# A change to a kernel

A Trainium2 kernel in Tile. Each change is traced through the code before it is run; then its result is given, and at the end why.

## The inputs

From the reference program:

~~~python
D_MODEL = 1024
BATCH = 1
SEQ = 256
DEPTH = 1
DEC_BATCH = 1
DEC_SEQ = 2048
PAST_LEN = 512
GRID_W = 64
N_HEADS = 4
HEAD_DIM = 64
V_DIM = 2 * HEAD_DIM
ATTN_WIDTH = N_HEADS * V_DIM
QK_WIDTH = N_HEADS * 2 * HEAD_DIM
N_FOUR_GROUPS = 4
FOUR_GROUP = 128
FOUR_WIDTH = N_FOUR_GROUPS * FOUR_GROUP
PROJ_WIDTH = 2 * QK_WIDTH + ATTN_WIDTH + FOUR_WIDTH
MIX_WIDTH = ATTN_WIDTH + FOUR_WIDTH
D_FF = 4 * D_MODEL
ROPE_BASE = 10000.0
ROPE_AXIS_DIM = HEAD_DIM // 2
Q_BLOCK = 128
EPS = 1e-6
kernel_name = "hybrid_diffattn_fnet_prefix_dit_step"
_drawn_inputs = setup_inputs
def setup_inputs(seed: int = 0) -> dict:
    key = jax.random.key(seed)
    ks = jax.random.split(key, 24)
    f32 = jnp.float32
    nrm = lambda k, shape, s: (jax.random.normal(k, shape, f32) * s)
    return {
        'x_prompt': nrm(ks[0], (BATCH, SEQ, D_MODEL), 1.0),
        'x_sample': nrm(ks[1], (DEC_BATCH, DEC_SEQ, D_MODEL), 1.0),
        'c': nrm(ks[2], (DEC_BATCH, D_MODEL), 1.0),
        'cache_k': nrm(ks[3], (DEC_BATCH, DEPTH, PAST_LEN, N_HEADS, 2, HEAD_DIM), 1.0),
        'cache_v': nrm(ks[4], (DEC_BATCH, DEPTH, PAST_LEN, N_HEADS, V_DIM), 1.0),
        'c_ctx': nrm(ks[5], (D_MODEL,), 1.0),
        'w_mod': nrm(ks[6], (DEPTH, D_MODEL, 6 * D_MODEL), 0.5 * D_MODEL ** -0.5),
        'b_mod': nrm(ks[7], (DEPTH, 6 * D_MODEL), 0.02),
        'norm1_g': 1.0 + nrm(ks[8], (DEPTH, D_MODEL), 0.02),
        'w_in': nrm(ks[9], (DEPTH, D_MODEL, PROJ_WIDTH), D_MODEL ** -0.5),
        'q_norm_g': 1.0 + nrm(ks[10], (DEPTH, HEAD_DIM), 0.02),
        'k_norm_g': 1.0 + nrm(ks[11], (DEPTH, HEAD_DIM), 0.02),
        'lambda_q1': nrm(ks[12], (DEPTH, HEAD_DIM), 0.1),
        'lambda_k1': nrm(ks[13], (DEPTH, HEAD_DIM), 0.1),
        'lambda_q2': nrm(ks[14], (DEPTH, HEAD_DIM), 0.1),
        'lambda_k2': nrm(ks[15], (DEPTH, HEAD_DIM), 0.1),
        'subln_g': 1.0 + nrm(ks[16], (DEPTH, V_DIM), 0.02),
        'w_four': nrm(ks[17], (DEPTH, N_FOUR_GROUPS, FOUR_GROUP, FOUR_GROUP), FOUR_GROUP ** -0.5),
        'w_out': nrm(ks[18], (DEPTH, MIX_WIDTH, D_MODEL), MIX_WIDTH ** -0.5),
        'norm2_g': 1.0 + nrm(ks[19], (DEPTH, D_MODEL), 0.02),
        'w1': nrm(ks[20], (DEPTH, D_MODEL, D_FF), D_MODEL ** -0.5),
        'w2': nrm(ks[21], (DEPTH, D_FF, D_MODEL), D_FF ** -0.5),
    }
def setup_inputs(seed=0):
    import zlib
    import numpy as np
    out = dict(_drawn_inputs(seed))
    spreads = {}
    factors = {'cache_k': 4.783,
     'cache_v': 4.024,
     'norm1_g': 3.117,
     'q_norm_g': 8.0,
     'k_norm_g': 2.759,
     'lambda_q1': 8.0,
     'lambda_k1': 3.667,
     'lambda_q2': 64.0,
     'lambda_k2': 8.0,
     'subln_g': 23.943,
     'norm2_g': 6.17}
    for name, (base, spread) in spreads.items():
        noise = np.random.default_rng([zlib.crc32(name.encode()), seed]).standard_normal(out[name].shape)
        drawn = base * np.exp(spread * noise) if base else spread * noise
        out[name] = __import__('jax').numpy.asarray(drawn.astype(out[name].dtype))
    for name, factor in factors.items():
        out[name] = (out[name] * factor).astype(out[name].dtype)
    return out
~~~

## The kernel

This version passes the check below. Parts that the changes do not touch are left out, as marked.

~~~python
import math
from contextlib import ExitStack
import numpy as np
import concourse.bass as bass
import concourse.tile as tile
from concourse import mybir
from concourse.masks import make_identity
F32 = mybir.dt.float32
F32R = mybir.dt.float32r
AF = mybir.ActivationFunctionType
ALU = mybir.AluOpType
AX = mybir.AxisListType
PSUM = bass.MemoryType.PSUM
DRAM = bass.MemoryType.DRAM
P = 128
D = 1024
KD = D // P
# ... lines 18 to 22 left out
DFF = 4096
# ... lines 24 to 26 left out
TSTEP, AVS = 5.2, 6
FULL = (4, 14)
PSCALE = 512 / math.sqrt(256 * 128)
def f32(ap):
    return ap.bitcast(F32)
def body(tc, a, out):
    nc = tc.nc
    ctx = ExitStack()
    with ctx:
# ... lines 36 to 55 left out
        ident = cst("ident", [P, P])
# ... lines 57 to 61 left out
        modc = cst("modc", [P, 48, 2])
        scale1 = cst("scale1", [P, KD, 2])
        scale2 = cst("scale2", [P, KD, 2])
# ... lines 65 to 146 left out
        def mk_gate(pps, dst, c0, s, halves=(0, 1)):
            for hf in halves:
                pg = pps.tile([P, 512], F32, tag="pg", name=f"pg{c0}_{s}_{hf}", bufs=1)
                for j in range(4):
                    col = modc[:, c0 + hf * 4 + j, s:s + 1]
                    nc.tensor.matmul(pg[:, j * P:(j + 1) * P], col.to_broadcast([P, P]), ident, start=True, stop=True)
                nc.scalar.copy(dst[:, hf * 512:hf * 512 + 512], pg)
        def norm(pool, xt, nm, dst=None):
            junk = pool.tile([P, D], mybir.dt.bfloat16, tag="nsq", name=f"nsq{nm}", bufs=1)
# ... lines 156 to 158 left out
            rs = pool.tile([P, 1], F32, tag="nrs", name=f"nrs{nm}")
            pow_mhalf(rs, ss, 1)
            nc.vector.tensor_scalar_mul(xt if dst is None else dst, xt, rs)
        def mod_T(pool, pps, xn, scale, shift0, s, nm, bufs=1):
            hT = pool.tile([P, KD, P], F32, tag="hT", name=f"hT{nm}", bufs=bufs)
            for b in range(2):
                pt = pps.tile([P, 4, P], F32, tag="pt", name=f"pt{nm}_{b}")
# ... lines 166 to 168 left out
                for j in range(4):
                    k = b * 4 + j
                    nc.scalar.activation(hT[:, k, :], pt[:, j, :], AF.Identity,
                                         bias=modc[:, shift0 + k, s:s + 1], scale=scale[:, k, s:s + 1])
            return hT
        right = ExitStack()
        with ExitStack() as c1:
            p1 = c1.enter_context(tc.tile_pool(name="p1", bufs=2))
            wp = c1.enter_context(tc.tile_pool(name="p1w", bufs=1))
            pp = c1.enter_context(tc.tile_pool(name="p1p", bufs=2, space=PSUM))
            pps = c1.enter_context(tc.tile_pool(name="p0p", bufs=1, space=PSUM))
# ... lines 180 to 182 left out
            def t2r(nm):
                return po.tile([P, 512], F32R, tag="t2r", name=nm, bufs=6)
            X, HH, PJ, RS, QK = {}, {}, {}, {}, {}
# ... lines 186 to 203 left out
            def squares(i, m, single=False):
                if m == 0:
                    RS[i] = (p1.tile([P, 16], F32, tag="qss", name=f"qss{i}"), p1.tile([P, 16], F32, tag="qrs", name=f"qrs{i}"))
                ss, rs = RS[i]
                sq = t2(f"sq{i}_{m}")
                nc.scalar.activation(sq, PJ[i, m], AF.Square)
                nc.vector.tensor_reduce(ss[:, m * 8:m * 8 + 8], sq.rearrange("p (g d) -> p g d", d=64), axis=AX.X, op=ALU.add)
                c = slice(m * 8, m * 8 + 8) if single else slice(0, 16)
                if m == 1 or single:
                    nc.vector.tensor_scalar(ss[:, c], ss[:, c], 1.0 / 64, EPS, op0=ALU.mult, op1=ALU.add)
                    nc.gpsimd.tensor_tensor(rs[:, c], ss[:, c], mhalf[:, c], op=ALU.pow)
# ... lines 215 to 219 left out
            def qk_post(i, ms=(0, 1), dst=None):
# ... lines 221 to 224 left out
                rs = RS[i][1]
# ... lines 226 to 254 left out
            def head_T(src, nm):
                pt = pp.tile([P, 4, P], F32, tag="pt", name=f"pt{nm}")
# ... lines 257 to 259 left out
                ptf = pt.rearrange("p h t -> p (h t)")
# ... lines 261 to 344 left out
            with tc.manual_schedule():
                with tc.tile_pool(name="p0r", bufs=3) as rows, tc.tile_pool(name="p0m", bufs=KD - 3, side="right") as more:
# ... lines 347 to 356 left out
                    pt0 = [pp.tile([P, 4, P], F32, tag="pt", name=f"pta0_{b}") for b in range(2)]
# ... lines 358 to 375 left out
                with tc.tile_pool(name="p0h", bufs=6, reuse_waits="tile") as halves:
# ... lines 377 to 414 left out
                    pt1 = [pp.tile([P, 4, P], F32, tag="pt", name=f"pta1_{b}") for b in range(2)]
# ... lines 416 to 438 left out
                po = c1.enter_context(tc.tile_pool(name="p1o", bufs=2, reuse_waits="tile"))
# ... lines 440 to 449 left out
            wm, LAST = None, N1 - 1
# ... lines 451 to 557 left out
        with ExitStack() as c2:
            yp = c2.enter_context(tc.tile_pool(name="f_y", bufs=1, side="right", reuse_waits="tile"))
            ft = c2.enter_context(tc.tile_pool(name="f_t", bufs=2, reuse_waits="tile"))
            fw = c2.enter_context(tc.tile_pool(name="f_w", bufs=1, reuse_waits="tile"))
            pp = c2.enter_context(tc.tile_pool(name="f_p", bufs=2, space=PSUM, reuse_waits="tile"))
# ... lines 563 to 573 left out
            def pab(nm):
                return pp.tile([P, 512], F32, tag="ab", name=f"pab{nm}", bufs=5)
# ... lines 576 to 617 left out
            def even_odd(n, t):
                d, T = DD[n], n // P // 2
                ps = pp.tile([P, 512], F32, tag="y", name=f"rev{n}_{t}", bufs=3)
                nc.tensor.matmul(ps, jm, d[2 * T - 1 - t], start=True, stop=False)
                nc.tensor.matmul(ps, kn if t == 0 else k0, d[(2 * T - t) % (2 * T)], start=False, stop=True)
# ... lines 623 to 625 left out
                if t == 0:
                    V.tensor_copy(o[0:1, :], d[T][0:1, :])
# ... lines 628 to 633 left out
            def prep(n):
                for _ in range(min(n, len(PREP))):
                    fn, *args = PREP.pop(0)
                    fn(*args)
            def head_T2(m, pt):
                for h in range(H):
                    nc.tensor.transpose(pt[:, h * P:h * P + P], qko[m][:, h * P:h * P + P], ident)
                return [f32(x).rearrange("p (h t) -> p h t", h=H) for x in split(pt, f"qkT{LAST}_{m}")]
            with tc.manual_schedule():
                ptq = [pp.tile([P, 512], F32, tag="y", name=f"pt{LAST}_{m}", bufs=3) for m in range(2)]
# ... lines 644 to 646 left out
                jm, k0, kn = (fw.tile([P, P], F32, tag=x, name=x) for x in ("jm", "k0", "kn"))
                for t in (jm, k0, kn):
                    nc.gpsimd.memset(t, 0.0)
                nc.gpsimd.tensor_copy(jm[:, 1:P], ident[:, P - 1:0:-1])
                nc.gpsimd.tensor_copy(k0[:, 0:1], ident[:, 0:1])
                nc.gpsimd.tensor_scalar(kn[:, 0:1], ident[:, 0:1], -1.0, 0.0, op0=ALU.mult, op1=ALU.add)
# ... lines 653 to 667 left out
                A = [None] * 4
# ... lines 669 to 682 left out
                for nm in ("c256", "s256", "c1024", "s1024", "c512", "s512"):
                    MT[nm] = [dft(m, nm, t) for t, m in enumerate(mats[nm])]
# ... lines 685 to 690 left out
                for g in range(4):
                    B = ab(g, 1, [O[t] for t in range(4)], so, 512, "o")
# ... lines 693 to 702 left out
                for n, (ea, ma, eb, mb), w, p in (
# ... lines 704 to 707 left out
                    for g in range(4):
# ... lines 709 to 714 left out
                        if n == "e" and g == 0:
                            q_store(LAST, parts[1])
# ... lines 717 to 722 left out
        with ExitStack() as c3_:
            aks = [kv_even.enter_context(tc.tile_pool(name="a_ke", bufs=1, side="right", reuse_waits="tile")),
                   c3_.enter_context(tc.tile_pool(name="a_ko", bufs=1, side="right", reuse_waits="tile"))]
# ... lines 726 to 728 left out
            pS = c3_.enter_context(tc.tile_pool(name="a_ps", bufs=1, space=PSUM, reuse_waits="tile"))
# ... lines 730 to 756 left out
            class Group:
                def __init__(self, hd, g):
                    self.hd, self.g, self.nm = hd, g, f"{hd.nm}_{g}"
                    self.S, self.mx, self.sm, self.p0, self.p1, self.tot = {}, {}, {}, {}, {}, {}
                    self.pt, self.A = {}, {}
                    self.po = None
# ... lines 763 to 770 left out
                def bank(self, nm, tag):
                    if self.edge is not None:
                        self.edge += 1
                        tag = "pt" if self.edge % 7 > 4 else "S"
# ... lines 775 to 777 left out
                def fill(self, j, m, b):
# ... lines 779 to 784 left out
                    S = self.bank(f"S{self.nm}_{j}_{m}_{b}", "S")
# ... lines 786 to 793 left out
                def exp(self, j, m, b):
# ... lines 795 to 807 left out
                    nc.scalar.activation(dst, S, AF.Exp, bias=self.mx[j][:, m, 6:7], accum_out=self.sm[j][:, m, b:b + 1])
# ... lines 809 to 830 left out
                def tr(self, kb):
                    if not kb:
                        self.edge = -1 if self.last else None
                    pt = self.bank(f"pt{self.nm}_{kb}", "pt")
                    for t in range(2):
                        for j in range(2):
                            c = (t * 2 + j) * P
                            nc.tensor.transpose(pt[:, c:c + P], self.p0[j][:, (kb + t) * P:(kb + t + 1) * P], ident)
                    self.pt[kb] = pt
                def ah(self, kb):
                    full = kb in self.hd.vf
                    t = at.tile([P, 512], F32 if full else F32R, tag="af" if full else "ah", name=f"ah{self.nm}_{kb}", bufs=2 if full else 4)
                    nc.scalar.copy(t, self.pt[kb])
                    self.A[kb] = [t]
                def al(self, kb):
                    t = at.tile([P, 512], F32R, tag="al", name=f"al{self.nm}_{kb}", bufs=4)
                    nc.vector.tensor_sub(t, self.pt[kb], f32(self.A[kb][0]))
                    self.A[kb].append(t)
                def mul(self, kb):
                    if self.po is None:
                        self.po = pS.tile([P, 512], F32, tag="po", name=f"po{self.nm}")
                    A = self.A.pop(kb)
                    for t in range(2):
# ... lines 854 to 857 left out
                        if len(A) == 1:
                            nc.tensor.matmul(self.po[:, 0:256], self.hd.vf[kb][:, t, :], A[0][:, c], start=first, stop=last)
                        else:
                            mm3(self.po[:, 0:256], self.hd.V[:, kb + t, 0, :], self.hd.V[:, kb + t, 1, :], A[0][:, c], A[1][:, c], first, last)
                def o1(self):
                    self.oT = at.tile([P, 256], F32, tag="oT", name=f"oT{self.nm}")
                    nc.scalar.copy(self.oT, self.po[:, 0:256])
                def o2(self):
                    for j in range(2):
                        nc.tensor.transpose(self.po[:, 256 + j * P:256 + j * P + P], self.oT[:, j * P:j * P + P], ident)
                def o3(self):
                    self.o = at.tile([P, 256], F32, tag="o", name=f"o{self.nm}")
                    nc.vector.tensor_copy(self.o, self.po[:, 256:512])
                def o4(self):
                    osq = at.tile([P, P], F32, tag="osq", name=f"osq{self.nm}", bufs=1)
                    self.oss = at.tile([P, 4], F32, tag="oss", name=f"oss{self.nm}")
                    for j in range(2):
                        nc.scalar.activation(osq, self.o[:, j * P:j * P + P], AF.Square, accum_out=self.oss[:, j:j + 1])
# ... lines 876 to 883 left out
            class Prompt(Group):
# ... lines 885 to 887 left out
                def scores(self, j):
                    self.S[j] = self.bank(f"S{self.nm}_{j}", "pt")
# ... lines 890 to 896 left out
                def exp(self, j):
# ... lines 898 to 900 left out
                    for m, d in enumerate((self.p0[j], self.p1[j])):
                        nc.scalar.activation(d, S[:, m * 256:m * 256 + 256], AF.Exp, bias=self.tl[j][:, m:m + 1],
                                             accum_out=self.tl[j][:, 2 + m:3 + m])
# ... lines 904 to 910 left out
                def ah(self):
                    t = at.tile([P, 512], F32R, tag="ahp", name=f"ah{self.nm}", bufs=1)
                    nc.scalar.copy(t, self.pt[0])
                    self.A[0] = [t]
                def al(self):
                    t = at.tile([P, 512], F32R, tag="alp", name=f"al{self.nm}", bufs=1)
                    nc.vector.tensor_sub(t, self.pt[0], f32(self.A[0][0]))
                    self.A[0].append(t)
                def mul(self):
                    self.po = self.bank(f"po{self.nm}", "pt")
                    super().mul(0)
                def o2(self):
                    self.po = self.bank(f"oo{self.nm}", "pt")
                    super().o2()
            ev = []
            def add(t, fn, *args):
                ev.append((t, len(ev), fn, args))
            T = TSTEP
            u = T / 5.0
            def load_wout():
# ... lines 931 to 934 left out
                for n, k in ((0, 0), (0, 1), (1, 2), (1, 3), (2, 4), (2, 5), (2, 6), (2, 7)):
                    w = f32(ts[n])[:, k % 2 * D:k % 2 * D + D] if n < 2 else f32(ts[n])[:, (k - 4) * D:(k - 3) * D]
                    nc.sync.dma_start(w, wv[:, k, :])
                    WOUT.append(w)
            for h in range(H):
                hd, hp = Head(0, h), Head(1, h)
                base = h * 32 * T
                add(base - 18 * T + 0.7 if h else -3.04 * T, hd.load_k)
                add(base - 14 * T + 0.7 if h else 0.9 * T, hd.load_v)
                add(base - 13 * T + 0.7 if h else 0.91 * T, hp.load_k)
                add(base - 13 * T + 0.71 if h else 0.92 * T, hp.load_v)
                gp, r = Prompt(hp, 0), base + 10 * T
                add(r - 2 * T, gp.qload)
                for j in range(2):
                    for t, fn in ((5.25, gp.scores), (5.85, gp.rowmax), (6.33, gp.exp), (8.0, gp.combine)):
                        add(r + t * u, fn, j)
                    r += 2 * T
                for t, fn, *args in ((5.25, gp.tr, 0), (6.33, gp.ah), (6.95, gp.al), (15.25, gp.mul), (16.33, gp.o1),
                                     (25.25, gp.o2), (25.9, gp.o3), (27.32, gp.o4), (28.557, gp.o5), (29.0, gp.o6)):
                    add(r + t * u, fn, *args)
                for g in range(hd.ng):
                    gr = Group(hd, g)
                    add(base - 2 * T + 0.6 * u if base else -3.03 * T, gr.qload)
                    for st in range(4):
                        j, m = divmod(st, 2)
                        t0 = base + st * T
                        for b in range(hd.nbk):
                            add(t0 - T + (0.76 + 0.66 * b) * u, gr.fill, j, m, b)
                            add(t0 - T + (1.26 + 0.66 * b) * u, gr.rowmax, j, m, b)
# ... lines 964 to 968 left out
                    for q in range(4):
                        w = base + (AVS + q) * T
# ... lines 971 to 976 left out
                        for n, kb in enumerate(order):
# ... lines 978 to 981 left out
                            add(w + T + (3.9 + 0.01 * n) * u, gr.mul, kb)
                    w = base + (AVS + 5) * T + 1.0 * u
                    for t, fn in ((0, gr.o1), (0.4, gr.o2), (0.75, gr.o3), (2.32, gr.o4), (3.557, gr.o5), (4.0, gr.o6)):
                        add(w + t * u, fn)
                    base += 4 * T
            add(base - 16 * T, load_wout)
            with tc.manual_schedule():
                for _, _, fn, args in sorted(ev, key=lambda e: (e[0], e[1])):
                    fn(*args)
        ORDER = (1, 6, 2, 7, 5, 4, 3)
        NF = DFF // P // 2
        w1s = a["w1"][0].rearrange("(k p) f -> p k f", p=P)
        RAW, HR = {}, {}
        def bf(q):
            b, f = divmod(q, NF)
            return b, (NF - 1 - f if b % 2 else f)
        def raw(nm, src):
            t = ms1.tile([P, 512], F32, tag="raw", name=nm, bufs=8)
            nc.sync.dma_start(t.rearrange("p (k f) -> p k f", f=src.shape[-1]) if len(src.shape) == 3 else t, src)
            return t
        def w_load(q):
            RAW[q] = {}
            for n in range(2):
                c0 = n * (DFF // 2) + bf(q)[1] * P
                for m in range(2):
                    nm = f"a{n + 1}{m + 1}"
                    RAW[q][nm] = raw(f"{nm}_{q}", w1s[:, 4 * m:4 * m + 4, c0:c0 + P])
        def hr_load(nm, src):
            t = ms1.tile([P, 4, 384], F32, tag="hr", name=nm, bufs=3)
            nc.sync.dma_start(t, src)
            return t
        def h_load(b, p):
            HR[b, p] = hr_load(f"hr{b}_{p}", hop[p][b])
# ... lines 1015 to 1018 left out
        def op(nm, shared=True):
# ... lines 1020 to 1029 left out
        def t_prep(n):
# ... lines 1031 to 1033 left out
            hi, lo = op(f"T{n}", n % (16 + AHEAD) < OPB)
            nc.scalar.copy(hi, src)
            nc.vector.tensor_sub(lo, src, f32(hi))
            TO[n] = hi, lo
        def s_load(m):
            i, r = divmod(m, 12)
            b, c = divmod(r, 4)
            SR[m] = hr_load(f"sr{m}", sop[PO[i]][b][:, 4 * c:4 * c + 4, :])
        def s_prep(m):
            src = SR[m // 2][:, m % 2 * 2:m % 2 * 2 + 2, :]
            pool, bufs = (ms2s, 2) if m % 3 < 2 else (own["t6"], 1)
            hi, lo = (pool.tile([P, 2, 384], F32R, tag=f"s{x}", name=f"s{x}{m}", bufs=bufs) for x in "hl")
            nc.scalar.copy(hi, src)
            nc.vector.tensor_sub(lo, src, f32(hi))
# ... lines 1048 to 1054 stand in the diff
        ITEMS.append((NQ - 1, 3))
        def wset(q):
            return q - 1 if q and q % NF == 0 else q
        WO5, HO, LO = {}, {}, []
        LEFT = {1: "a11", 2: "a12", 3: "s4", 4: "a22", 5: "s1", 6: "s2", 7: "s3"}
        def w_cast(n):
            if n < len(ITEMS):
                q, p = wset(ITEMS[n][0]), ITEMS[n][1]
                if (q, p) not in WO5:
                    WO5[q, p] = op(f"W{q}_{p}")
                    nc.scalar.copy(WO5[q, p][0], RAW[q][LEFT[p]])
                    LO.append((q, p))
        def w_low():
            for q, p in LO:
                hi, lo = WO5[q, p]
                nc.vector.tensor_sub(lo, RAW[q][LEFT[p]], f32(hi))
            LO.clear()
# ... lines 1072 to 1077 left out
        def h_prep(b, p):
            src = HR.pop((b, p))
            pool = hpa if p in (1, 6) else hp
# ... lines 1081 to 1083 left out
                nc.scalar.copy(hi[:, c, :], t)
                nc.vector.tensor_sub(lo[:, c, :], t, f32(hi[:, c, :]))
            HO[b, p] = hi, lo
        def w_ahead():
            R = RAW[0]
            for n in (1, 2):
                R[f"s{n}"] = f32(ms2s.tile([P, 2, 384], F32R, tag="sl", name=f"wsa{n}", bufs=2)).rearrange("p a b -> p (a b)")[:, 0:512]
            nc.vector.tensor_add(R["s1"], R["a21"], R["a22"])
            nc.vector.tensor_sub(R["s2"], R["s1"], R["a11"])
            nc.vector.tensor_sub(R["a21"], R["a11"], R["a21"])
            R["s3"] = R["a21"]
        def mlp_ahead(part):
            if part == 0:
                for n in range(2):
# ... lines 1098 to 1110 stand in the diff
        fss = cst("fss", [P, 4])
        with ExitStack() as c4, ExitStack() as c4x, ExitStack() as c4w:
            t4 = c4.enter_context(tc.tile_pool(name="o_t", bufs=2, reuse_waits="tile"))
            wp = c4.enter_context(tc.tile_pool(name="o_w", bufs=1, reuse_waits="tile"))
            tx = c4x.enter_context(tc.tile_pool(name="o_x", bufs=2, reuse_waits="tile"))
            wp0 = c4w.enter_context(tc.tile_pool(name="o_w0", bufs=1, reuse_waits="tile"))
            pp = c4.enter_context(tc.tile_pool(name="o_p", bufs=2, space=PSUM, reuse_waits="tile"))
            g1 = [wp.tile([P, D], F32, tag=f"g1_{s}", name=f"g1_{s}") for s in range(2)]
            WO = [[[q.tile([P, 512], F32R, tag=f"wo{x}{hf}_{k}", name=f"wo{x}{hf}_{k}") for k in range(KD)] for x in "hl"]
                  for hf, q in ((0, wp0), (1, wp))]
            M, XT, XN, HT, PS = {}, {}, {}, {}, {}
            def w_split(hf):
                c = slice(hf * 512, hf * 512 + 512)
                wh, wl = WO[hf]
                for k in range(KD):
                    nc.scalar.copy(wh[k], WOUT[k][:, c])
                    nc.vector.tensor_sub(wl[k], WOUT[k][:, c], f32(wh[k]))
            def mix_load(i):
                src = a["x_prompt"][0][i * P:i * P + P] if i < 2 else a["x_sample"][0][i * P - NP:i * P - NP + P]
                if i == LAST:
                    XT[i] = [f32(ms2s.tile([P, 2, 384], F32R, tag="sh", name=f"xo{i}_{hf}", bufs=2)).rearrange("p a b -> p (a b)")[:, 0:512]
                             for hf in range(2)]
                    for hf in range(2):
                        nc.sync.dma_start(XT[i][hf], src[:, hf * 512:hf * 512 + 512])
                else:
                    XT[i] = tx.tile([P, D], F32, tag="x", name=f"xo{i}", bufs=3)
                    nc.sync.dma_start(XT[i], src)
                am = tx.tile([P, 512], F32, tag="am", name=f"am{i}")
                nc.sync.dma_start(am, att[i])
                mT = tx.tile([P, 8, P], F32, tag="mT", name=f"mT{i}")
                nc.sync.dma_start(mT[:, 4:8, :], four[:, i * P:i * P + P].rearrange("(k p) t -> p k t", p=P))
                M[i] = am, mT
            def mix(i):
                am, mT = M[i]
                pm = pp.tile([P, 4, P], F32, tag="pm", name=f"pmx{i}", bufs=1)
                for k in range(4):
                    nc.tensor.transpose(pm[:, k, :], am[:, k * P:k * P + P], ident)
                nc.scalar.activation(mT[:, 0:4, :], pm, AF.Copy, scale=cols[:, 96:97])
                mh = t4.tile([P, KD, P], F32R, tag="mh", name=f"mh{i}")
                ml = t4.tile([P, KD, P], F32R, tag="ml", name=f"ml{i}")
                nc.vector.tensor_copy(mh, mT)
                nc.vector.tensor_sub(ml, mT, f32(mh))
# ... lines 1153 to 1163 stand in the diff
                gt = t4.tile([P, 512], F32, tag="gt", name=f"gt{i}_{hf}")
                nc.vector.tensor_mul(gt, PS.pop((i, hf)), g1[s][:, hf * 512:hf * 512 + 512])
                nc.vector.tensor_add(x_half(i, hf), x_half(i, hf), gt)
            def x_store(i):
                if i == LAST:
                    for hf in range(2):
                        nc.sync.dma_start(xnew[i][:, hf * 512:hf * 512 + 512], XT[i][hf])
                else:
                    nc.sync.dma_start(xnew[i], XT[i])
            def x_norm(i):
                XN[i] = t4.tile([P, D], F32, tag="xn", name=f"xn{i}")
                norm(t4, XT[i], f"b{i}", XN[i])
            def finish(i):
                s = 1 if i < 2 else 0
                HT[i] = mod_T(t4, pp, XN.pop(i), scale2, 24, s, f"b{i}", bufs=4)
                t = i % NTH
                b, c = t // 3, slice(t % 3 * P, t % 3 * P + P)
                if i < NTH:
                    if t == NTH - 1:
                        for p, k in ((1, 0), (2, 4)):
                            nc.sync.dma_start(hop[p][b][:, :, c], HT[i][:, k:k + 4, :])
                    return
                ha, hb = HT.pop(t), HT.pop(i)
                b11, b21, b12, b22 = ha[:, 0:4, :], ha[:, 4:8, :], hb[:, 0:4, :], hb[:, 4:8, :]
                T = [t4.tile([P, 4, P], F32, tag="ht", name=f"ht{n}_{t}", bufs=6) for n in range(4)]
                nc.gpsimd.tensor_sub(T[0], b12, b11)
                nc.gpsimd.tensor_sub(T[1], b22, T[0])
                nc.gpsimd.tensor_sub(T[2], b22, b12)
                nc.gpsimd.tensor_sub(T[3], T[1], b21)
                for p, src in ((1, b11), (6, T[1]), (2, b21), (7, T[2]), (5, T[0]), (4, T[3]), (3, b22)):
# ... lines 1194 to 1222 stand in the diff
                        c4x.close()
# ... lines 1224 to 1248 stand in the diff
            pp = c5.enter_context(tc.tile_pool(name="m_p", bufs=2, space=PSUM, reuse_waits="tile"))
            PSB, U, G = {}, {}, {}
            def w_add(q, n):
                R = RAW[q]
                x, y, f = (("a21", "a22", nc.vector.tensor_add), ("s1", "a11", nc.vector.tensor_sub),
                           ("a11", "a21", nc.vector.tensor_sub), ("a12", "s2", nc.vector.tensor_sub))[n]
                t = t5.tile([P, 512], F32, tag=f"ws{n}", name=f"ws{n}_{q}", bufs=1)
                f(t, R[x], R[y])
                R[f"s{n + 1}"] = t
            TS = {}
            def ts_load(k):
                TS[k] = ms1.tile([P, 4, 384], F32, tag="hr", name=f"ts{k}", bufs=3).rearrange("p a b -> p (a b)").rearrange("p (n c) -> p n c", n=3)
                nc.sync.dma_start(TS[k][:, 0:2, :], w2s[:, 0, k, :].rearrange("p (n c) -> p n c", n=2))
                nc.sync.dma_start(TS[k][:, 2, :], w2s[:, 1, k, 512:1024])
# ... lines 1263 to 1267 left out
            def mms(q, p):
                b = q // NF
                bank = {1: "A", 2: "A", 6: "B", 7: "B", 5: "C", 3: "C", 4: "D"}[p]
                first = p in (1, 6, 5, 4)
                if first:
                    PSB[q, bank] = pp.tile([P, 384], F32, tag=f"p{bank}", name=f"p{bank}{q}")
                ps = PSB[q, bank]
                (wh, wl), (hh, hl) = WO5[wset(q), p], HO[b, p]
# ... lines 1276 to 1282 left out
            def squares():
                for q, nm, z in SQ:
                    g = t5.tile([P, 384], F32, tag=f"g{nm}", name=f"g{nm}_{q}")
                    nc.scalar.activation(g, z, AF.Relu)
                    nc.scalar.activation(g, g, AF.Square)
                    G[q, nm] = g
                SQ.clear()
            def post(q, p, ps):
                def new(nm):
                    U[q, nm] = t5.tile([P, 384], F32, tag=f"u{nm}", name=f"u{nm}_{q}")
                    return U[q, nm]
                if p == 1:
                    nc.scalar.copy(new("s"), ps)
                elif p == 6:
                    nc.vector.tensor_add(new("2"), ps, U[q, "s"])
                elif p == 2:
                    SQ.append((q, "11", ps))
                elif p == 7:
                    nc.vector.tensor_add(new("3"), ps, U[q, "s"])
                else:
                    z = new("z")
                    if p == 4:
                        nc.vector.tensor_sub(z, U[q, "3"], ps)
                    else:
                        nc.vector.tensor_add(z, ps, U[q, "3" if p == 5 else "2"])
                    SQ.append((q, {5: "22", 4: "21", 3: "12"}[p], z))
            def g_add(q, n):
                g11, g12, g21, g22 = (G[q, x] for x in ("11", "12", "21", "22"))
                t = t5.tile([P, 384], F32, tag="gs", name=f"gs{n}_{q}", bufs=4)
                if n == 0:
                    nc.gpsimd.tensor_add(t, g12, g22)
                elif n == 1:
                    nc.gpsimd.tensor_sub(t, G[q, 0], g11)
                elif n == 2:
                    nc.gpsimd.tensor_sub(t, g11, g12)
                else:
                    nc.gpsimd.tensor_sub(t, g21, G[q, 1])
                G[q, n] = t
            def g_stores(q, n):
                b, fp = bf(q)
# ... lines 1323 to 1393 stand in the diff
                        nxt = (q % NF - NF, p)
                        if nxt in ((-3, 5), (-3, 4), (-2, 1)):
                            h_load(b + 1, {5: 1, 4: 6, 1: 2}[p])
                        if nxt in ((-2, 2), (-2, 5)):
                            h_halves(b + 1, *{2: (7, "h"), 5: (5, "l")}[p])
                        if nxt in ((-1, 1), (-1, 6)):
                            h_load(b + 1, {1: 4, 6: 3}[p])
                    if q in TSETS and p == 6:
                        ts_load(TSETS.index(q))
                    if q - 1 in TSETS and p == 1:
                        ts_sum(TSETS.index(q - 1))
                    if q - 1 in TSETS and p == 7:
                        k = TSETS.index(q - 1)
                        nc.sync.dma_start(tsum[k], TS.pop(k))
                    if q and p in (2, 7, 5, 4):
                        if p == 2:
                            squares()
# ... lines 1411 to 1415 left out
                    if q == NQ - 1 and p == 7:
# ... lines 1417 to 1420 left out
                    if q == NQ - 1 and p == 4:
# ... lines 1422 to 1425 left out
                squares()
                s_prep(1)
                g_stores(NQ - 2, 1)
                g_stores(NQ - 1, 0)
                for n in range(4):
                    g_add(NQ - 1, n)
                g_stores(NQ - 1, 1)
        with ExitStack() as c6:
            wk = own["wk"] = c6.enter_context(tc.tile_pool(name="y_w", bufs=2, reuse_waits="tile"))
            t6 = own["t6"] = c6.enter_context(tc.tile_pool(name="y_t", bufs=2, reuse_waits="tile"))
            pp = c6.enter_context(tc.tile_pool(name="y_p", bufs=2, space=PSUM, reuse_waits="tile"))
            g2 = [wk.tile([P, D], F32, tag=f"g2_{s}", name=f"g2_{s}", bufs=1) for s in range(2)]
            UU, U3, X, ST = {}, {}, {}, []
            def target(p, t):
                return {2: (t, 0), 5: (t + NTH, 1), 3: (t, 1), 4: (t + NTH, 0)}.get(p)
# ... lines 1441 to 1446 left out
            def y_post(i, b, j, ps):
# ... lines 1448 to 1466 left out
                tt, hf = target(p, t)
                s = 1 if tt < 2 else 0
                nc.vector.tensor_mul(c, c, g2[s][:, hf * 512:hf * 512 + 512])
                nc.vector.tensor_add(c, c, X[j])
                dst = out[0][0][tt * P:tt * P + P] if s else out[1][0][tt * P - NP:tt * P - NP + P]
                ST.append((dst[:, hf * 512:hf * 512 + 512], c))
# ... lines 1473 to 1477 left out
            for i in range(7):
                for k in range(16):
# ... lines 1480 to 1483 left out
                    elif k < AHEAD:
# ... lines 1485 to 1487 left out
            with tc.manual_schedule():
                pend, NM, loaded, KS = None, 7 * 24, 4, []
                for i in range(7):
                    for b in range(3):
                        ps = [pp.tile([P, 512], F32, tag="ps", name=f"ps{i}_{b}_{j}", bufs=6) for j in range(3)]
                        for k in range(16):
                            n, m = i * 16 + k, (i * 3 + b) * 8 + k // 2
                            for x in PREP.get((i, b, k), ()):
                                while loaded < 112 and loaded <= x + BLOCKS.get(PO[loaded // 16], 3):
# ... lines 1497 to 1517 left out
                            if i == 0 and b == 1 and k in (2, 6, 10, 14):
                                s, hf = divmod(k // 4, 2)
                                mk_gate(pp, g2[s], 40, s, (hf,))
# ... lines 1521 to 1537 left out
def _consts():
# ... lines 1539 to 1549 left out
    def odd(n, rows, scale):
# ... lines 1551 to 1554 left out
        return c * scale, s * scale
# ... lines 1556 to 1561 left out
    def part(v):
        b = v.astype(np.float32).view(np.uint32)
        return ((b + 0x7ff + ((b >> 12) & 1)) & np.uint32(0xfffff000)).view(np.float32)
    for n in ("2048", "1024", "512", "256"):
        for x in "cs":
            v = k[x + n]
            k[x + n] = np.stack([part(v), part(v - part(v))], 1)
# ... lines 1569 to 1572 left out
_OUTS = [(1, NP, D), (1, NS, D), (NP, 512), (NP, 512)]
def _build(nc, inputs):
# ... lines 1575 to 1581 left out
    outs = [nc.dram_tensor(f"out_{i}", s, F32, kind="ExternalOutput").ap() for i, s in enumerate(_OUTS)]
# ... lines 1583 to 1593 left out
~~~

## The check

Each version is built for the chip and then run in the instruction-level simulator with its race detector on. The run must end, and the outputs must be finite and agree with the reference within bounds. A version can fail by a data race, a semaphore race, a deadlock, NaN or inf, wrong values, a read of memory that it has not written, or a refusal by the build. The simulator fills memory that was never written with NaN and refuses most reads of bytes that still belong to an earlier tile. Tile gives a tile its slot at its first write; tiles of one tag take their slots in the order in which the code first writes them, while other ready work may be reordered; a deadlock over slots is found when the kernel is built. The race detector takes semaphore waits and drains, with what follows from them, as order. Queue order serves between TensorE's matmuls and transposes, except in the row-tile case below; on another engine it does not order a compute instruction's write after an earlier compute instruction's read, whatever the distance. It also counts as data races, when nothing orders them, two engines on one PSUM bank and 32-partition quadrant, reads included; two matmuls from different row tiles of one tiling mode into one bank and quadrant; and two Pool instructions in which different Q7 cores both read or both write the same 16 partitions, the cores being counted from each operand's start partition. A wait on an engine's compute instruction covers its earlier compute instructions. Most reads of SBUF or PSUM bytes last written under another tensor's name are refused, padding included.

## Change 1, to the kernel above

~~~diff
--- before.py
+++ after.py
@@ -1048,7 +1048,7 @@
             SO[m] = hi, lo
         LEAD = 4
         NQ = 3 * NF
-        TSETS = [b * NF + q for b, q0, w in ((0, 3, 5), (1, 1, 6), (2, 1, 5)) for q in range(q0, q0 + 2 * w, 2)]
+        TSETS = [b * NF + q for b, q0, w in ((0, 4, 5), (1, 1, 6), (2, 1, 5)) for q in range(q0, q0 + 2 * w, 2)]
         ITEMS = []
         for q in range(NQ):
             ITEMS += [(q, 1), (q, 6)] + ([(q - 1, 3)] if q else []) + [(q, 2), (q, 7), (q, 5), (q, 4)]
@@ -1098,13 +1098,16 @@
                     h_prep(0, ORDER[n])
                     w_cast(n)
                     w_low()
-                w_cast(2)
-                w_low()
-            else:
+            elif part == 1:
                 for n in range(2):
                     h_load(0, ORDER[n + 3])
+                w_cast(2)
                 w_cast(3)
+            else:
                 w_low()
+                R = RAW[0]
+                nc.vector.tensor_sub(R["a12"], R["a12"], R["s2"])
+                R["s4"] = R["a12"]
         NTH = NT // P // 2
         seq = [i + s * NTH for i in range(NTH) for s in range(2)]
         LAST = seq[-1]
@@ -1153,11 +1156,13 @@
                 M[i] = mh, ml
             def x_half(i, hf):
                 return XT[i][hf] if i == LAST else XT[i][:, hf * 512:hf * 512 + 512]
-            def out_mm(i, hf):
+            def out_mm(i, hf, k0=0, k1=KD):
                 mh, ml = M[i]
-                po = PS[i, hf] = pp.tile([P, 512], F32, tag="po", name=f"po4_{i}_{hf}", bufs=3)
+                if not k0:
+                    PS[i, hf] = pp.tile([P, 512], F32, tag="po", name=f"po4_{i}_{hf}", bufs=3)
+                po = PS[i, hf]
                 wh, wl = WO[hf]
-                for k in range(KD):
+                for k in range(k0, k1):
                     mm3(po, mh[:, k, :], ml[:, k, :], wh[k], wl[k], k == 0, k == KD - 1)
             def out_post(i, hf):
                 s = 1 if i < 2 else 0
@@ -1194,29 +1199,42 @@
                     nc.sync.dma_start(hop[p][b][:, :, c], src)
             with tc.manual_schedule():
                 N4 = len(seq)
-                mix_load(seq[0])
-                mix_load(seq[1])
+                s0, s1, s2 = seq[:3]
+                mix_load(s0)
+                mix_load(s1)
+                mix(s0)
                 w_split(0)
-                mix(seq[0])
-                out_mm(seq[0], 0)
-                mk_gate(pp, g1[1], 16, 1)
-                mix(seq[1])
+                out_mm(s0, 0, 0, 4)
+                mix(s1)
+                out_mm(s0, 0, 4)
+                mk_gate(pp, g1[1], 16, 1, (0,))
                 w_split(1)
                 kv_even.close()
                 ms1 = ctx.enter_context(tc.tile_pool(name="m_s1", bufs=2, side="right"))
                 ms2s = ctx.enter_context(tc.tile_pool(name="m_s2s", bufs=2, side="right", reuse_waits="tile"))
-                mix_load(seq[2])
-                out_mm(seq[1], 0)
-                mk_gate(pp, g1[0], 16, 0)
-                out_post(seq[0], 0)
-                out_mm(seq[0], 1)
-                out_post(seq[1], 0)
-                for n, i in enumerate(seq):
-                    if n > 1:
-                        out_mm(i, 0)
-                    if n and n + 1 < N4:
+                mix_load(s2)
+                out_mm(s1, 0)
+                mk_gate(pp, g1[0], 16, 0, (0,))
+                out_post(s0, 0)
+                out_mm(s0, 1)
+                mk_gate(pp, g1[1], 16, 1, (1,))
+                out_post(s1, 0)
+                mix(s2)
+                out_post(s0, 1)
+                x_store(s0)
+                x_norm(s0)
+                mix_load(seq[3])
+                out_mm(s1, 1)
+                mk_gate(pp, g1[0], 16, 0, (1,))
+                out_post(s1, 1)
+                x_store(s1)
+                x_norm(s1)
+                finish(s0)
+                for n, i in enumerate(seq[2:], 2):
+                    out_mm(i, 0)
+                    if n < N4 - 1:
                         mix(seq[n + 1])
-                    if 0 < n < N4 - 2:
+                    if n < N4 - 2:
                         mix_load(seq[n + 2])
                     if n == N4 - 1:
                         c4w.close()
@@ -1224,25 +1242,26 @@
                         ms2 = ctx.enter_context(tc.tile_pool(name="m_s2", bufs=2, side="right", reuse_waits="tile"))
                         c5r = ExitStack()
                         hpa = c5r.enter_context(tc.tile_pool(name="m_ha", bufs=1, side="right", reuse_waits="tile"))
+                    out_post(i, 0)
+                    if n == N4 - 1:
                         mlp_ahead(0)
-                    if n > 1:
-                        out_post(i, 0)
-                    if n:
-                        finish(seq[n - 1])
-                        out_mm(i, 1)
+                    finish(seq[n - 1])
+                    out_mm(i, 1)
                     if n == N4 - 1:
                         mlp_ahead(1)
                     out_post(i, 1)
+                    if n == N4 - 1:
+                        mlp_ahead(2)
                     x_store(i)
                     if n < N4 - 1:
                         x_norm(i)
-                    if n == N4 - 4:
+                    if n == N4 - 7:
                         w_load(0)
-                        for p in ORDER[:3]:
-                            h_load(0, p)
-                        w_load(1)
+                    if n in (N4 - 6, N4 - 5, N4 - 4):
+                        h_load(0, ORDER[n - N4 + 6])
                     if n == N4 - 3:
                         w_ahead()
+                        w_load(1)
         with c5r, ExitStack() as c5:
             hp = c5.enter_context(tc.tile_pool(name="m_h", bufs=1, reuse_waits="tile"))
             t5 = c5.enter_context(tc.tile_pool(name="m_t", bufs=2, reuse_waits="tile"))
@@ -1323,71 +1342,82 @@
                 for p, x in (((1, "11"), (4, "22"), (2, "21")) if n == 0 else ((5, 0), (6, 1), (7, 2), (3, 3))):
                     nc.sync.dma_start(sop[p][b][:, fp, :], G[q, x])
             FIN = {}
+            def flat(nm):
+                return ms1.tile([P, 4, 384], F32, tag="hr", name=nm, bufs=3).rearrange("p a b -> p (a b)")
             def fin_norm():
                 rs = fss[:, 3:4]
+                xn = FIN["x"] = flat("xnf")
                 for hf in range(2):
-                    junk = t5.tile([P, 384], F32, tag="gs", name=f"nsqf{hf}", bufs=4).bitcast(mybir.dt.bfloat16)[:, 0:512]
-                    nc.scalar.activation(junk, XT[LAST][hf], AF.Square, accum_out=fss[:, hf:hf + 1])
+                    nc.scalar.activation(xn[:, hf * 512:hf * 512 + 512], XT[LAST][hf], AF.Square, accum_out=fss[:, hf:hf + 1])
                 nc.vector.tensor_add(fss[:, 2:3], fss[:, 0:1], fss[:, 1:2])
                 nc.vector.tensor_scalar(fss[:, 2:3], fss[:, 2:3], 1.0 / D, EPS, op0=ALU.mult, op1=ALU.add)
                 pow_mhalf(rs, fss[:, 2:3], 1)
-                xn = f32(hp.tile([P, 4, 384], F32R, tag="mhh3", name="xnf")).rearrange("p a b -> p (a b)")
+            def fin_scale():
                 for hf in range(2):
-                    nc.vector.tensor_scalar_mul(xn[:, hf * 512:hf * 512 + 512], XT[LAST][hf], rs)
-                FIN["x"] = xn
-            def flat(nm):
-                return ms1.tile([P, 4, 384], F32, tag="hr", name=nm, bufs=3).rearrange("p a b -> p (a b)")
-            def fin_T():
-                h = FIN["h"] = flat("hf")[:, 0:1024].rearrange("p (k t) -> p k t", t=P)
-                for n, (bank, k0, k1) in enumerate((("C", 0, 3), ("D", 3, 6), ("D", 6, 8))):
-                    pt = pp.tile([P, 384], F32, tag=f"p{bank}", name=f"ptf{n}")
-                    for k in range(k0, k1):
-                        nc.tensor.transpose(pt[:, (k - k0) * P:(k - k0 + 1) * P], FIN["x"][:, k * P:(k + 1) * P], ident)
-                    for k in range(k0, k1):
-                        nc.scalar.activation(h[:, k, :], pt[:, (k - k0) * P:(k - k0 + 1) * P], AF.Identity,
-                                             bias=modc[:, 24 + k, 0:1], scale=scale2[:, k, 0:1])
+                    nc.vector.tensor_scalar_mul(FIN["x"][:, hf * 512:hf * 512 + 512], XT[LAST][hf], fss[:, 3:4])
+            def fin_T(n):
+                if n == 0:
+                    FIN["h"] = flat("hf")[:, 0:1024].rearrange("p (k t) -> p k t", t=P)
+                h = FIN["h"]
+                bank, k0, k1 = (("C", 0, 3), ("D", 3, 6), ("D", 6, 8))[n]
+                pt = pp.tile([P, 384], F32, tag=f"p{bank}", name=f"ptf{n}")
+                for k in range(k0, k1):
+                    nc.tensor.transpose(pt[:, (k - k0) * P:(k - k0 + 1) * P], FIN["x"][:, k * P:(k + 1) * P], ident)
+                for k in range(k0, k1):
+                    nc.scalar.activation(h[:, k, :], pt[:, (k - k0) * P:(k - k0 + 1) * P], AF.Identity,
+                                         bias=modc[:, 24 + k, 0:1], scale=scale2[:, k, 0:1])
             FC = slice(2 * P, 3 * P)
             def fin_load():
                 FIN["a"] = flat("haf")[:, 0:1024].rearrange("p (n k t) -> p n k t", n=2, t=P)
                 for n, p in enumerate((1, 2)):
                     nc.sync.dma_start(FIN["a"][:, n], hop[p][2][:, :, FC])
-            def fin_sums():
-                T = flat("tf").rearrange("p (n k t) -> p n k t", n=3, t=P)
+            def fin_sums(n):
                 b11, b21, b12, b22 = FIN["a"][:, 0], FIN["a"][:, 1], FIN["h"][:, 0:4, :], FIN["h"][:, 4:8, :]
-                nc.gpsimd.tensor_sub(T[:, 0], b12, b11)
-                nc.gpsimd.tensor_sub(T[:, 1], b22, T[:, 0])
-                nc.gpsimd.tensor_sub(b12, b22, b12)
-                nc.gpsimd.tensor_sub(T[:, 2], T[:, 1], b21)
-                FIN["t"] = ((5, T[:, 0]), (6, T[:, 1]), (7, b12), (4, T[:, 2]), (3, b22))
+                if n == 0:
+                    T = FIN["T"] = flat("tf").rearrange("p (n k t) -> p n k t", n=3, t=P)
+                    nc.vector.tensor_sub(T[:, 0], b12, b11)
+                    nc.vector.tensor_sub(T[:, 1], b22, T[:, 0])
+                else:
+                    T = FIN["T"]
+                    nc.vector.tensor_sub(b12, b22, b12)
+                    nc.vector.tensor_sub(T[:, 2], T[:, 1], b21)
+                    FIN["t"] = ((5, T[:, 0]), (6, T[:, 1]), (7, b12), (4, T[:, 2]), (3, b22))
             def fin_store():
                 for p, t in FIN["t"]:
                     nc.sync.dma_start(hop[p][2][:, :, FC], t)
-            FINISH = {1: (fin_norm,), 3: (fin_T,), 4: (fin_load,), 6: (fin_sums,), 7: (fin_store,)}
+            FINISH = {10: (fin_norm, ()), 12: (fin_scale, ()), 13: (fin_T, (0,)), 14: (fin_T, (1,)), 15: (fin_T, (2,)),
+                      16: (fin_load, ()), 19: (fin_sums, (0,)), 21: (fin_sums, (1,)), 22: (fin_store, ())}
+            CASTS = ((), (4,), (5,), (8, 6), (7,), (9,), (10, 11))
             with tc.manual_schedule():
-                w_cast(LEAD)
                 for n, (q, p) in enumerate(ITEMS):
                     b, last = q // NF, q % NF == NF - 1 and q // NF < 2
-                    w_low()
-                    w_cast(n + LEAD + 1)
-                    squares()
                     if n < 4:
                         h_prep(0, ORDER[n + 2])
-                        if n + 5 < 7:
+                        if n < 2:
                             h_load(0, ORDER[n + 5])
+                    w_low()
+                    for c in CASTS[n] if n < len(CASTS) else (n + LEAD + 1,):
+                        w_cast(c)
+                    squares()
                     ps = mms(q, p)
-                    for fn in FINISH.get(n, ()):
-                        fn()
+                    fn, args = FINISH.get(n, (None, ()))
+                    if fn:
+                        fn(*args)
                     if n == 5:
                         h_prep(0, 3)
+                    early = q == 0 and p == 6
+                    if early:
+                        post(q, p, ps)
                     nw = q + 1
-                    if p == 1 and wset(q) == q:
+                    if q and p == 1 and wset(q) == q:
                         w_add(q, 3)
                     if nw < NQ and wset(nw) == nw:
-                        for x in {6: (0, 1), 2: (2,)}.get(p, ()):
+                        for x in ({7: (0, 1), 5: (2,)} if q == 0 else {6: (0, 1), 2: (2,)}).get(p, ()):
                             w_add(nw, x)
-                    if p == 7 and q + 2 < NQ and wset(q + 2) == q + 2:
+                    if p == (7 if q else 5) and q + 2 < NQ and wset(q + 2) == q + 2:
                         w_load(q + 2)
-                    post(q, p, ps)
+                    if not early:
+                        post(q, p, ps)
                     if last:
                         h_prep(b + 1, p)
                     if b < 2:
~~~

### Trace

1. The diff, hunk by hunk.
 - `TSETS` block 0 starts at 4 instead of 3. This touches the `ts` users of tag `hr` (3 slots).
 - `mlp_ahead` gains a third part. W cast 2 moves, so does the low part of cast 3, and `a12` of set 0 becomes `s4` in place.
 - `out_mm` takes `k0, k1`. PSUM tag `po` has 3 bufs.
 - The prologue of the output stage is peeled by hand: `mk_gate` per half, `mix`, `mix_load`, `x_norm`, `finish(s0)`.
 - The loop runs from n = 2. `w_load(0)` moves to n = N4-7, the h loads are spread, and `w_load(1)` comes after `w_ahead`.
 - `fin_*` is split and moved to n = 10..22. `xnf` moves into `hr`, and the sums move to VectorE.
 - `CASTS` replaces the first seven trips of the cast lead. `w_add` and `w_load` move for q = 0, and `post(0, 6)` is early.

2. Indices. The cut at `LAST` and the 2304 rows give NTH = 9, N4 = 18 and seq = 0, 9, 1, 10, ... 8, 17. With NF = 16, `ITEMS` is: 0..5 = (0; 1,6,2,7,5,4); 6 (1,1), 7 (1,6), 8 (0,3), 9 (1,2), 10 (1,7), 11 (1,5), 12 (1,4); 13 (2,1), 14 (2,6), 15 (1,3), 16 (2,2), 18 (2,5), 19 (2,4); 21 (3,6), 28 (4,6).

3. `out_mm(s0, 0, 0, 4)` allocates because `not k0` holds, and runs k = 0..3 with first = (k == 0). `mix(s1)` then transposes into `pm`, a different bank, so the zero region of `po` keeps its bits. `out_mm(s0, 0, 4)` takes `PS[i, hf]` and ends at k = 7. The sum is whole.

4. `po` slots. The order is (s0,0), (s1,0), (s0,1), (s1,1), (s2,0). (s1,1) needs one released slot, and `out_post(s0, 0)` stands before it. (s2,0) comes after all four posts. Banks are pm 1 + pg 1 + po 3 + pt 2 = 7.

5. Is every half of `g1` written before it is read? `out_post(s0,0)` reads g1[1] half 0, written by `mk_gate(..., 1, (0,))`. `out_post(s1,0)` reads g1[0] half 0, written before `out_post(s0,0)`. `out_post(s0,1)` and `out_post(s1,1)` come after the `(1,)` calls for s = 1 and s = 0. The names `pg16_s_hf` stay distinct.

6. Slots of the prologue.
 - `mh`/`ml` (2): `mix(s2)` needs s0 finished, and `out_mm(s0, 1)` is before it. `mix(seq[3])` at n = 2 needs `out_mm(s1, 1)`, which is before it.
 - `am`/`mT` (2): `mix_load(seq[3])` follows `mix(s1)`.
 - `x` (3): `mix_load(seq[3])` follows `x_store(s0)` and `x_norm(s0)`. `seq[4]` at n = 2 follows `x_norm(s1)`.
 - `xn` (2): s0 and s1 are live together, then `finish(s0)`. `finish(seq[1])` at n = 2 comes before `x_norm(seq[2])`.
 A middle trip, n = 9: `mix(seq[10])` takes the `mh`/`ml` slots and `mix_load(seq[11])` the `x` slot that seq[8] left; its `am`/`mT` take what seq[9] left. The last loads are n = 15 -> seq[17] and n = 16 -> `mix(seq[17])`. Each tile is loaded once and finished once, seq[16] at n = 17 and tile 17 by `fin_*`.

7. At n = 17 `c4x` closes. Are its tiles dead? `XT[16th]` was stored and normed at n = 16, and `XT[LAST]` lives in `ms2s` `sh`. `WO[0]` in `wp0` was last read by `out_mm(i, 0)`, ahead of the close.

8. Do the h loads read complete `hop[p][0]`? Columns for t = 0..2 end with tile 11, seq[5], finished at n = 6. The loads are at n = 12, 13, 14, so the stores are earlier in the program and Tile tracks them.

9. `mlp_ahead`. Part 0 preps h 1 and 6 and casts items 0 and 1. Part 1 loads h 7 and 5 into the two freed `hr` slots, then casts (0,2) = a12 and (0,7) = s3. Part 2 calls `w_low()`, which reads a12 for its low part, and then `tensor_sub(R["a12"], R["a12"], R["s2"])`. Is a12 lost too early? Both the high and the low of (0,2) precede the overwrite. The formula matches entry 3 of `w_add`, and `if q and p == 1` drops the old one for set 0. Both operands are [P, 512] in SBUF from partition 0. `s2` is `wsa2`, written by `w_ahead` at n = 15.

10. Casts against mms. Before mms n the casts done are: n=0: 0-3; n=1: +4; n=2: +5; n=3: +8, 6; n=4: +7; n=5: +9; n=6: +10, 11; n=7: +12. Every item is cast before its mms, and its low part by the `w_low` of the next trip. Item 8 (low at n = 4) and item 11 (low at n = 7) are both ahead of use. From n = 7 on, `n + LEAD + 1` resumes at 12, so no item is skipped.

11. Op slots: the body of `op` is left out. Live operands before mms: n=3 {3,4,5,8,6}, n=6 {6..11} = 6, n=7 {7..12} = 6, n=8 {8..13} = 6. The old schedule held n..n+5 = 6, and at q = 15 it held all seven of set 15. So the count never exceeds what the old one needed. Item 8 outlives 6 and 7. That would matter only if a slot were bound to strict rotation, but Tile allocates from a free pool, and at n = 7 item 6's slot is free.

12. Sources of the casts. RAW[1] is loaded at n = 15 of the output stage. `w_add(1, 0)` and `w_add(1, 1)` run at (0,7), trip 3, and `w_add(1, 2)` at (0,5), trip 4. s2 of set 1 is cast at trip 4, s1 and s3 at trip 6. `w_add(1,3)` at trip 6 precedes cast 15 at trip 10. Tags `ws0..3` have one buffer each. `w_add(2,0)` at trip 7 needs the low of item 11, done by `w_low` at the start of trip 7. `w_add(2,1)` follows `w_add(1,3)`, the last reader of s2. Both close.

13. `w_load(2)` at trip 4 takes the four `raw` slots of set 0. The a12 slot is now `s4`: item 8 is cast at trip 3, its low part done at trip 4 before the load. a22 (item 5) is done at trip 3, and s3 in part 2. s1 and s2 sit in `ms2s`. `w_load(3)` at trip 10 needs a22 of set 1 (item 12, low at trip 8). Item 13 reads set 2 at trip 8, after its load.

14. `hr` slots. Loads 1, 6, 2, then 7, 5 after preps 1 and 6. Trip 0 preps 2 then loads 4; trip 1 preps 7 then loads 3. Preps of 5, 4 and 3 end at trip 5, so all three are free. xnf comes at 10, hf at 13, haf at 16. `tf` at 19 needs one, and xnf's last reader is `fin_T(2)` at 15. The next user is `ts_load(0)` at q = 4, trip 28, after `fin_store` at 22. With the old 3 it would fall on trip 21, which the first hunk avoids. At the other end, q = 12 loads set 4 at (12,6) and stores it at (13,7), before `h_load` at (13,5).

15. `fin` data. `fin_norm` writes squares into `xnf[:, 0:1024]`, and `fin_scale` overwrites all of it with x times `fss[:, 3:4]`. The transposes read exactly those 1024 columns. `fin_sums(0)` reads b12 before `fin_sums(1)` rewrites it, and T is 3·4·128 = 1536 columns, the full tile. `fin_load` at 16 reads tile 8's columns, stored by `finish(seq[16])`.

16. PSUM in `fin_T`. The four tags times two fill 8 banks. At trip 13 C0 was read at trip 8 and C1 stays open until 15, so ptf0 takes C0's bank. C2 arrives at 18, after C1 is free. For D, D0 and D1 were posted at 5 and 12, so ptf1 at 14 and ptf2 at 15 find them free. `first_mm` bits of an open group are not touched, since each tile owns its bank.

17. Early `post(0, 6)` needs `U[0, "s"]`, written by `post(0, 1)` at trip 0. It is called once only, by `if not early`.

18. Weighing. No fault was found. The riskiest new access is the in-place `R["a12"]`, read as s4 by cast 8 and then replaced by `w_load(2)`. The `w_low()` ahead of the subtraction and the one at the start of trip 4 close it. What remains open is the unseen body of `op` with items out of order. The forecast is a pass.

Verdict before the run: it passes the check (chance of passing: 87 in 100).

### Result

The version passed the check.

## Why change 1 passed

A near version deadlocked:

~~~text
DeadlockException: Deadlock detected!
Tile ws0_2_17561 (needed by I-17562, InstTensorTensor from kernel.py::1275) is waiting for a slot of tag 'ws0' of pool 'm_t' (bufs=1); all of that tag's slots are held by ws0_1_17455.
Tile a22_3_17642 (needed by I-17643, InstDMACopy from kernel.py::1000) is waiting for a slot of tag 'raw' of pool 'm_s1' (bufs=8); all of that tag's slots are held by a11_2_17459, a11_3_17636, a12_2_17461, a12_3_17638, a21_2_17463, a21_3_17640, a22_1_17125, a22_2_17465.
If the tiles on a line above must be live at the same time, raise bufs= for their tag or give some of them another tag.
[cut]
~~~

From that version to this one:

~~~diff
--- before.py
+++ after.py
@@ -1388,7 +1388,5 @@
             FINISH = {10: (fin_norm, ()), 12: (fin_scale, ()), 13: (fin_T, (0,)), 14: (fin_T, (1,)), 15: (fin_T, (2,)),
                       16: (fin_load, ()), 19: (fin_sums, (0,)), 21: (fin_sums, (1,)), 22: (fin_store, ())}
-            def casts(n):
-                return n + LEAD + 1 if n > 6 else (4, 5, 6, 7, 8, 10, 11)[n]
-            NCAST = [4]
+            CASTS = ((), (4,), (5,), (8, 6), (7,), (9,), (10, 11))
             with tc.manual_schedule():
                 for n, (q, p) in enumerate(ITEMS):
@@ -1399,7 +1397,6 @@
                             h_load(0, ORDER[n + 5])
                     w_low()
-                    while NCAST[0] < casts(n):
-                        w_cast(NCAST[0])
-                        NCAST[0] += 1
+                    for c in CASTS[n] if n < len(CASTS) else (n + LEAD + 1,):
+                        w_cast(c)
                     squares()
                     ps = mms(q, p)
@@ -1418,5 +1415,5 @@
                         for x in ({7: (0, 1), 5: (2,)} if q == 0 else {6: (0, 1), 2: (2,)}).get(p, ()):
                             w_add(nw, x)
-                    if p == 7 and q + 2 < NQ and wset(q + 2) == q + 2:
+                    if p == (7 if q else 5) and q + 2 < NQ and wset(q + 2) == q + 2:
                         w_load(q + 2)
                     if not early:
~~~

The easiest place to break is the single buffer of `ws0`. `w_add(2, 0)` runs at trip 7, item (1,6), and writes `ws0_2`, so every VectorE reader of `ws0_1` must stand earlier in that engine's order, and the ScalarE cast that reads it must not wait on the add. `ws0_1` is `s1` of set 1. Its last reader is the low part of item 11, (1,5), since `LEFT` gives 5: "s1". Here `CASTS` ends in `(10, 11)`, so item 11 is cast at trip 6 and `w_low()` at the head of trip 7 reads `s1` before the add.

In the near version `while NCAST[0] < casts(n)` stops one short of `casts(n)`: trip 6 casts only item 10, and item 11 waits for trip 7. Its low part then falls to trip 8, behind the add that waits for the slot. That is the first line of the message. The raw line likely follows: `a22_1` is also read by the low of item 12, cast at trip 8 and lowered at trip 9, behind the stuck add, while `w_load(3)` at trip 10 wants the slot.

The rule comes from the message and the stated slot rule: a `bufs=1` tag gives its slot only after the old tile's readers. In the kernel before the change, `w_cast(n + LEAD + 1)` also cast item 11 at trip 6. Moving `w_load(2)` to trip 4 does not touch this cycle.

On a chip. No chip run of this version is shown, and a pass in the simulator leaves that open.

The trace in hindsight. Step 12 decided it: it places the cast of `s1` at trip 6 and says `w_add(2,0)` at trip 7 "needs the low of item 11, done by `w_low` at the start of trip 7", exactly the order the near version lost. Step 13 closes `raw` the same way, with item 12 low at trip 8 before `w_load(3)` at trip 10. Step 18 names the in-place `a12` as riskiest, while the near run broke at `ws0`; both are closed. Step 11 rested on the left-out body of `op` and on allocation from a free pool; the pass settles that casting item 8 before 6 and 7 builds and runs there.

To carry over. When a software-pipelined cast order is changed in a manual schedule, list for each one-buffer tag the trip of the old tile's last read, the low part one trip after its cast included, and check that it precedes the next write of that tag on the same engine; count a `while x < limit` loop by hand.
